# Gate modulation columns moved into the first phase, convolution sums kept in PSUM, PSUM banks redistributed, and weight-split subtractions given to GpSimd

A Trainium2 kernel in Tile, reviewed for correctness before it was run.

## The reference

~~~python
import math
import jax, jax.numpy as jnp
from jax import lax
import numpy as np
D_MODEL = 2048
BATCH = 1
SEQ = 512
DEPTH = 1
D_MIX = D_MODEL
HEAD_DIM = 64
D_ATTN = D_MIX // 2
D_CONV = D_MIX - D_ATTN
N_Q_HEADS = D_ATTN // HEAD_DIM
N_KV_HEADS = 4
GQA_GROUP = N_Q_HEADS // N_KV_HEADS
D_KV = N_KV_HEADS * HEAD_DIM
WINDOW = 128
BLOCK = 128
CONV_WIDTH = 31
CONV_GROUPS = D_CONV // HEAD_DIM
N_BUCKETS = 32
MAX_DISTANCE = 128
LN_EPS = 1e-5
ALPHA = (2.0 * DEPTH) ** 0.25
BETA = (8.0 * DEPTH) ** -0.25
SPLIT_SIZES = (D_ATTN, D_KV, D_KV, D_ATTN, D_CONV, D_CONV, D_CONV)
D_IN = sum(SPLIT_SIZES)
SPLIT_POINTS = [int(s) for s in np.cumsum(SPLIT_SIZES)[:-1]]
kernel_name = "hybrid_conformer_swa_sink_deepnorm_adaln"
def layer_norm(x, g, b):
    xf = x.astype(jnp.float32)
    mu = jnp.mean(xf, axis=-1, keepdims=True)
    var = jnp.mean(jnp.square(xf - mu), axis=-1, keepdims=True)
    y = (xf - mu) * lax.rsqrt(var + LN_EPS)
    return (y * g.astype(jnp.float32) + b.astype(jnp.float32)).astype(x.dtype)
def t5_bucket(dist):
    max_exact = N_BUCKETS // 2
    d = jnp.maximum(dist, 1).astype(jnp.float32)
    large = max_exact + (jnp.log(d / max_exact) / math.log(MAX_DISTANCE / max_exact)
                         * (N_BUCKETS - max_exact)).astype(jnp.int32)
    large = jnp.minimum(large, N_BUCKETS - 1)
    return jnp.where(dist < max_exact, dist, large)
def banded_sink_attention(q, k, v, rel_bias, sinks):
    B, S = q.shape[0], q.shape[1]
    nb = S // BLOCK
    f32 = jnp.float32
    qb = q.astype(f32).reshape(B, nb, BLOCK, N_KV_HEADS, GQA_GROUP, HEAD_DIM)
    kb = k.astype(f32).reshape(B, nb, BLOCK, N_KV_HEADS, HEAD_DIM)
    vb = v.astype(f32).reshape(B, nb, BLOCK, N_KV_HEADS, HEAD_DIM)
    prev = lambda t: jnp.concatenate([jnp.zeros_like(t[:, :1]), t[:, :-1]], axis=1)
    kw = jnp.concatenate([prev(kb), kb], axis=2)
    vw = jnp.concatenate([prev(vb), vb], axis=2)
    scores = jnp.einsum('bnqhgd,bnkhd->bnhgqk', qb, kw) * (HEAD_DIM ** -0.5)
    qi = jnp.arange(BLOCK, dtype=jnp.int32)[:, None]
    kj = jnp.arange(2 * BLOCK, dtype=jnp.int32)[None, :]
    dist = qi + BLOCK - kj
    in_window = (dist >= 0) & (dist < WINDOW)
    bias = rel_bias.astype(f32)[t5_bucket(jnp.maximum(dist, 0))]
    bias = bias.transpose(2, 0, 1).reshape(N_KV_HEADS, GQA_GROUP, BLOCK, 2 * BLOCK)
    key_pos = jnp.arange(nb, dtype=jnp.int32)[:, None] * BLOCK - BLOCK + kj
    valid = in_window[None] & (key_pos[:, None, :] >= 0)
    scores = jnp.where(valid[None, :, None, None], scores + bias, jnp.finfo(f32).min)
    sink = jnp.broadcast_to(sinks.astype(f32).reshape(1, 1, N_KV_HEADS, GQA_GROUP, 1, 1),
                            scores.shape[:-1] + (1,))
    probs = jax.nn.softmax(jnp.concatenate([scores, sink], axis=-1), axis=-1)[..., :-1]
    out = jnp.einsum('bnhgqk,bnkhd->bnqhgd', probs, vw)
    return out.reshape(B, S, N_Q_HEADS * HEAD_DIM).astype(q.dtype)
def conformer_conv(glu_a, glu_b, conv_w, conv_b, ln_g, ln_b, w_pw, b_pw):
    u = glu_a * jax.nn.sigmoid(glu_b)
    u = lax.conv_general_dilated(
        u, conv_w.reshape(CONV_WIDTH, 1, D_CONV).astype(u.dtype),
        window_strides=(1,), padding=[(CONV_WIDTH - 1, 0)],
        dimension_numbers=('NWC', 'WIO', 'NWC'), feature_group_count=D_CONV) + conv_b
    u = jax.nn.silu(layer_norm(u, ln_g, ln_b))
    return u @ w_pw + b_pw
def setup_inputs(seed: int = 0) -> dict:
    key = jax.random.key(seed)
    ks = jax.random.split(key, 20)
    n = jax.random.normal
    f32 = jnp.float32
    x = n(ks[0], (BATCH, SEQ, D_MODEL), f32)
    c = n(ks[1], (BATCH, D_MODEL), f32)
    w_ada = 0.5 * D_MODEL ** -0.5 * n(ks[2], (DEPTH, D_MODEL, 3 * D_MODEL), f32)
    b_ada = 0.01 * n(ks[3], (DEPTH, 3 * D_MODEL), f32)
    col_scale = jnp.ones((D_IN,), f32).at[D_ATTN + D_KV:D_ATTN + 2 * D_KV].set(BETA)
    w_in = D_MODEL ** -0.5 * n(ks[4], (DEPTH, D_MODEL, D_IN), f32) * col_scale
    rel_bias = 0.5 * n(ks[5], (N_BUCKETS, N_Q_HEADS), f32)
    sinks = n(ks[6], (DEPTH, N_Q_HEADS), f32)
    conv_w = CONV_WIDTH ** -0.5 * n(ks[7], (DEPTH, CONV_WIDTH, D_CONV), f32)
    conv_b = 0.01 * n(ks[8], (DEPTH, D_CONV), f32)
    conv_ln_g = 1.0 + 0.01 * n(ks[9], (DEPTH, D_CONV), f32)
    conv_ln_b = 0.01 * n(ks[10], (DEPTH, D_CONV), f32)
    w_pw = BETA * D_CONV ** -0.5 * n(ks[11], (DEPTH, D_CONV, D_CONV), f32)
    b_pw = 0.01 * n(ks[12], (DEPTH, D_CONV), f32)
    w_out = BETA * D_MIX ** -0.5 * n(ks[13], (DEPTH, D_MIX, D_MODEL), f32)
    ln_g = 1.0 + 0.01 * n(ks[14], (DEPTH, D_MODEL), f32)
    ln_b = 0.01 * n(ks[15], (DEPTH, D_MODEL), f32)
    return {"x": x, "c": c, "w_ada": w_ada, "b_ada": b_ada, "w_in": w_in,
            "rel_bias": rel_bias, "sinks": sinks, "conv_w": conv_w, "conv_b": conv_b,
            "conv_ln_g": conv_ln_g, "conv_ln_b": conv_ln_b, "w_pw": w_pw, "b_pw": b_pw,
            "w_out": w_out, "ln_g": ln_g, "ln_b": ln_b}
def reference(x, c, w_ada, b_ada, w_in, rel_bias, sinks, conv_w, conv_b, conv_ln_g,
              conv_ln_b, w_pw, b_pw, w_out, ln_g, ln_b):
    c_act = jax.nn.silu(c)
    for l in range(DEPTH):
        mod = (c_act @ w_ada[l] + b_ada[l])[:, None, :]
        shift, scale, gate = jnp.split(mod, 3, axis=-1)
        h = x * (1.0 + scale) + shift
        proj = h @ w_in[l]
        q, k, v, g_attn, glu_a, glu_b, g_conv = jnp.split(proj, SPLIT_POINTS, axis=-1)
        y_attn = banded_sink_attention(q, k, v, rel_bias, sinks[l]) * jax.nn.silu(g_attn)
        y_conv = conformer_conv(glu_a, glu_b, conv_w[l], conv_b[l], conv_ln_g[l], conv_ln_b[l],
                                w_pw[l], b_pw[l]) * jax.nn.silu(g_conv)
        y = jnp.concatenate([y_attn, y_conv], axis=-1) @ w_out[l]
        x = layer_norm(ALPHA * x + gate * y, ln_g[l], ln_b[l])
    return x
_first_inputs = setup_inputs
def setup_inputs(seed=0):
    import zlib
    import numpy as np
    out = dict(_first_inputs(seed))
    spreads = {}
    factors = {'b_ada': 8.0,
     'rel_bias': 8.0,
     'sinks': 8.0,
     'conv_b': 8.0,
     'conv_ln_g': 8.0,
     'conv_ln_b': 8.0,
     'b_pw': 8.0,
     'ln_g': 5.574,
     'ln_b': 5.499}
    for name, (base, spread) in spreads.items():
        noise = np.random.default_rng([zlib.crc32(name.encode()), seed]).standard_normal(out[name].shape)
        drawn = base * np.exp(spread * noise) if base else spread * noise
        out[name] = __import__('jax').numpy.asarray(drawn.astype(out[name].dtype))
    for name, factor in factors.items():
        out[name] = (out[name] * factor).astype(out[name].dtype)
    return out
_narrow_inputs = setup_inputs
def setup_inputs(seed=0):
    out = dict(_narrow_inputs(seed))
    wider = {'rel_bias': 3.31,
     'sinks': 6.63,
     'conv_ln_g': 12.0,
     'conv_ln_b': 12.0,
     'b_pw': 11.45,
     'ln_g': 6.27,
     'ln_b': 6.27}
    for name, times in wider.items():
        mean = out[name].mean()
        out[name] = (mean + times * (out[name] - mean)).astype(out[name].dtype)
    return out
_drawn_inputs = setup_inputs
def setup_inputs(seed=0):
    import zlib
    import numpy as np
    out = dict(_drawn_inputs(seed))
    spreads = {}
    factors = {}
    for name, (base, spread) in spreads.items():
        noise = np.random.default_rng([zlib.crc32(name.encode()), seed]).standard_normal(out[name].shape)
        drawn = base * np.exp(spread * noise) if base else spread * noise
        out[name] = __import__('jax').numpy.asarray(drawn.astype(out[name].dtype))
    for name, factor in factors.items():
        out[name] = (out[name] * factor).astype(out[name].dtype)
    return out
~~~

## The kernel before

This version passed the check below.

~~~python
import math
from contextlib import ExitStack
import numpy as np
import concourse.bass as bass
import concourse.tile as tile
from concourse import mybir
from concourse.masks import make_identity
F32 = mybir.dt.float32
F32R = mybir.dt.float32r
BF16 = mybir.dt.bfloat16
AF = mybir.ActivationFunctionType
ALU = mybir.AluOpType
PSUM = bass.MemoryType.PSUM
DRAM = bass.MemoryType.DRAM
P = 128
S = 512
D = 2048
NK = D // P
D_ATTN = 1024
D_CONV = 1024
NC8 = D_CONV // P
HD = 64
NKV = 4
GRP = 4
NB = S // P
HALF = S // 2
TAPS = 31
PAD = TAPS - 1
N_BUCKETS = 32
MAX_DISTANCE = 128
EPS = 1e-5
ALPHA = 2.0 ** 0.25
BIG = 3.0e38
C_K = 1024
C_V = 1280
C_GA = 1536
C_A = 2560
C_B = 3584
C_GC = 4608
SM_ADA = 0
SM_CB = 48
SM_LG = 56
SM_LB = 64
SM_PB = 72
SM_CW = 80
SM_N = 80 + 8 * TAPS
N_FIXED = 3
LEAD = 7.0
PART = (2, 4)
N_WARM = 5
N_WARM2 = 2
FIRST_PARTS = 2
WA_BUFS = 4
STAGES = (0, 6, 9)
BUDGET = {"glu": 3.6, "kv": 2.4, "qg": 3.0, "gc": 2.4, "oa": 2.4, "pw": 1.2, "oc": 3.6}
def ab_cols(i):
    return [(C_A + i * P, P), (C_B + i * P, P)]
def plan():
    done = {i: 0 for i in range(N_FIXED, NC8)}
    items, fixed, n_h = [("h", 0)], 0, 1
    dma, pe = 8.5, 11.0
    while n_h < NK:
        item = None
        i = min(done, key=lambda j: (done[j], j))
        n = min(n_h - done[i], PART[1])
        if pe - dma < LEAD:
            if fixed < n_h:
                item, dma, pe = ("fix", fixed), dma + 1.1, max(pe, dma + 2) + 3.9
                fixed += 1
            elif n >= min(PART[0], n_h):
                item, dma, pe = ("rot", i, done[i], n), dma + 0.37 * n, max(pe, dma + 2) + 1.3 * n
                done[i] += n
        if item is None:
            item, dma = ("h", n_h), dma + 6.6
            n_h += 1
        items.append(item)
    items += [("fix", k) for k in range(fixed, NK)]
    rest = sorted(done, key=lambda j: (done[j], j))
    return items + [("rot", i, done[i], NK - done[i]) for i in rest if done[i] < NK]
def parts_of(k0, n):
    m = -(-n // 4)
    cuts = [k0 + n * a // m for a in range(m + 1)]
    return list(zip(cuts[:-1], cuts[1:]))
def w_in_blocks():
    blocks = []
    for item in plan():
        if item[0] == "fix":
            blocks.append((item, item[1], 1, [c for i in range(N_FIXED) for c in ab_cols(i)]))
        elif item[0] == "rot":
            for ka, kb in parts_of(*item[2:]):
                blocks.append((("rot", item[1], ka), ka, kb - ka, ab_cols(item[1])))
    for c in [C_K, C_V] + [x + 256 * j for j in range(NKV) for x in (0, C_GA)] + [C_GC + 256 * j for j in range(4)]:
        for k in range(0, NK, 4):
            blocks.append((("col", c, k), k, 4, [(c, 256)]))
    return blocks
def bucket_runs():
    max_exact = N_BUCKETS // 2
    runs = []
    for d in range(P):
        if d < max_exact:
            b = d
        else:
            big = np.log(np.float32(d) / np.float32(max_exact)) / np.float32(math.log(MAX_DISTANCE / max_exact))
            b = min(max_exact + int(np.float32(big * np.float32(N_BUCKETS - max_exact))), N_BUCKETS - 1)
        if runs and runs[-1][0] == b:
            runs[-1][2] = d + 1
        else:
            runs.append([b, d, d + 1])
    return runs
def build(tc, xT, x, c, wadaT, smalls, win, wpw, wout, relT, sinks, ln_g, ln_b, out):
    nc = tc.nc
    es = ExitStack()
    blocks, off = {}, 0
    for key, k0, n, cols in w_in_blocks():
        width = n * sum(w for _, w in cols)
        blocks[key] = (off, width)
        off += P * width
    pp = es.enter_context(tc.tile_pool(name="pp", bufs=1))
    dram = es.enter_context(tc.tile_pool(name="dram", bufs=1, space=DRAM))
    ones = pp.tile([P, P], F32, name="ones")
    nc.vector.memset(ones, 1.0)
    ones_r = pp.tile([P, P], F32R, name="ones_r")
    nc.vector.tensor_copy(ones_r, ones)
    sm = pp.tile([P, SM_N], F32, name="sm")
    mod = pp.tile([P, 48], F32, name="mod")
    eps = pp.tile([P, 1], F32, name="eps")
    nc.vector.memset(eps, EPS)
    first = pp.tile([P, 1], F32, name="first")
    nc.scalar.activation(first, eps, AF.Silu)
    ident = pp.tile([P, P], F32, name="ident")
    hh = pp.tile([P, NK, S], F32R, name="hh")
    hl = pp.tile([P, NK, S], F32R, name="hl")
    wp = es.enter_context(tc.tile_pool(name="wp", bufs=3, reuse_waits="tile"))
    cvp = es.enter_context(tc.tile_pool(name="cvp", bufs=10, reuse_waits="tile"))
    def split(raw, hi, lo, hi_engine=None):
        nc.scalar.activation(hi, raw, AF.Copy)
        nc.vector.tensor_tensor(lo, raw, hi.bitcast(F32), op=ALU.subtract)
    def load_w(src, off, width, pool=None, space=1024):
        pool = pool or wp
        raw = pool.tile([P, space], F32, name="wr")
        nc.sync.dma_start(raw[:, :width], src[off:off + P * width].rearrange("(p e) -> p e", p=P))
        hi = pool.tile([P, space], F32R, name="wh")
        lo = pool.tile([P, space], F32R, name="wl")
        split(raw[:, :width], hi[:, :width], lo[:, :width])
        return hi, lo
    def mm3(ps, lh, ll, rh, rl, start, stop):
        nc.tensor.matmul(ps, lh, rh, start=start, stop=False)
        nc.tensor.matmul(ps, lh, rl, start=False, stop=False)
        nc.tensor.matmul(ps, ll, rh, start=False, stop=stop)
    def silu_c(pool, psp, tag):
        warm = psp.tile([P, S], F32, name="warm", tag=tag)
        for i in range(N_WARM):
            nc.tensor.matmul(warm[:, :P], ones, ones, start=True, stop=True)
        crow = pool.tile([P, D], F32, name="wa", bufs=WA_BUFS)[0:1, :]
        nc.sync.dma_start(crow, c)
        cb = pool.tile([P, D], F32, name="cb", bufs=1)
        parts = [slice(i * S, (i + 1) * S) for i in range(4)]
        chl = [(hh[0:1, NK - 4 + i, :], hl[0:1, NK - 4 + i, :]) for i in range(4)]
        for part, (hi, lo) in zip(parts, chl):
            split(crow[:, part], hi, lo)
        for part, (hi, lo) in zip(parts, chl):
            ps = psp.tile([P, S], F32, name="psc", tag=tag)
            nc.tensor.matmul(ps, ones_r[0:1, :], hi, start=True, stop=False)
            nc.tensor.matmul(ps, ones_r[0:1, :], lo, start=False, stop=True)
            nc.scalar.activation(cb[:, part], ps, AF.Silu)
        warm = psp.tile([P, S], F32, name="warm", tag=tag)
        for i in range(N_WARM2):
            nc.tensor.matmul(warm[:, :P], ones, cb[:, D - P:], start=True, stop=True)
        return cb
    def ada(pool, cb, js, parts=1):
        wa = [pool.tile([P, D], F32, name="wa", bufs=WA_BUFS) for j in js]
        step = D // parts
        for i in range(parts):
            part = slice(i * step, (i + 1) * step)
            for j, w in zip(js, wa):
                junk = pool.tile([P, D], BF16, name="junk", bufs=1)
                nc.sync.dma_start(w[:, part], wadaT[j * P:(j + 1) * P, part])
                first = sm[:, SM_ADA + j:SM_ADA + j + 1] if i == 0 else mod[:, j:j + 1]
                nc.vector.tensor_tensor_reduce(junk[:, part], w[:, part], cb[:, part], 1.0, first, ALU.mult, ALU.add,
                                               mod[:, j:j + 1])
    glu = {}
    ph1 = ExitStack()
    p1 = ph1.enter_context(tc.tile_pool(name="p1", bufs=2))
    ps1 = ph1.enter_context(tc.tile_pool(name="ps1", bufs=2, space=PSUM))
    fixed = [ps1.tile([P, S], F32, name=f"fix{t}", bufs=1) for t in range(2 * N_FIXED)]
    cb = silu_c(p1, ps1, "rot")
    nc.sync.dma_start(sm, smalls)
    acc = {(i, t): p1.tile([P, S], F32, name=f"acc{i}_{t}", bufs=1) for i in range(N_FIXED, NC8) for t in range(2)}
    def chunk(k):
        ada(p1, cb, (NK + k, k), FIRST_PARTS if k == 0 else 1)
        xt = p1.tile([P, S], F32, name="xt")
        nc.sync.dma_start(xt, xT[k * P:(k + 1) * P, :])
        s1 = p1.tile([P, 1], F32, name="s1")
        nc.vector.tensor_scalar_add(s1, mod[:, NK + k:NK + k + 1], 1.0)
        h = p1.tile([P, S], F32, name="h")
        nc.scalar.activation(hh[:, k, :], xt, AF.Identity, bias=mod[:, k:k + 1], scale=s1)
        nc.scalar.activation(h, xt, AF.Identity, bias=mod[:, k:k + 1], scale=s1)
        nc.vector.tensor_tensor(hl[:, k, :], h, hh[:, k, :].bitcast(F32), op=ALU.subtract)
    def fix(k):
        wh, wl = load_w(win, *blocks["fix", k], p1, N_FIXED * 256)
        for t in range(2 * N_FIXED):
            cs = slice(t * P, (t + 1) * P)
            mm3(fixed[t], wh[:, cs], wl[:, cs], hh[:, k, :], hl[:, k, :], k == 0, k == NK - 1)
    def new_u():
        u = cvp.tile([P, PAD + S], F32, name="u")
        nc.gpsimd.memset(u[:, :PAD], 0.0)
        return u
    def rot(i, k0, n):
        ps = [ps1.tile([P, S], F32, name="rot") for _ in range(2)]
        for ka, kb in parts_of(k0, n):
            wh, wl = load_w(win, *blocks["rot", i, ka])
            for t in range(2):
                for k in range(ka, kb):
                    o = (k - ka) * 256 + t * P
                    mm3(ps[t], wh[:, o:o + P], wl[:, o:o + P], hh[:, k, :], hl[:, k, :], k == k0, k == k0 + n - 1)
        for t in (0, 1):
            if k0 == 0:
                nc.scalar.activation(acc[i, t], ps[t], AF.Copy)
            else:
                nc.vector.tensor_tensor(acc[i, t], ps[t], acc[i, t], op=ALU.add)
        if k0 + n == NK:
            make_u(i, acc[i, 0], acc[i, 1])
    def make_u(i, a, b):
        sig = p1.tile([P, S], F32, name="sig", bufs=1)
        nc.scalar.activation(sig, b, AF.Sigmoid)
        glu[i] = new_u()
        nc.vector.tensor_tensor(glu[i][:, PAD:], a, sig, op=ALU.mult)
    cv = {}
    def conv_steps():
        for i0 in range(0, NC8, 2):
            for j in range(TAPS):
                for i in (i0, i0 + 1):
                    w = sm[:, SM_CW + i * TAPS + j:SM_CW + i * TAPS + j + 1]
                    if j == 0:
                        cv[i] = cvp.tile([P, PAD + S], F32, name="cv", tag="u")
                        nc.vector.tensor_scalar(cv[i][:, :S], glu[i][:, :S], w, sm[:, SM_CB + i:SM_CB + i + 1],
                                                op0=ALU.mult, op1=ALU.add)
                    else:
                        nc.vector.scalar_tensor_tensor(cv[i][:, :S], glu[i][:, j:j + S], w, cv[i][:, :S],
                                                       op0=ALU.mult, op1=ALU.add)
                    yield 0.6
    conv = conv_steps()
    def take(gen, budget):
        while budget > 0:
            cost = next(gen, None)
            if cost is None:
                return
            budget -= cost
    for item in plan():
        {"h": chunk, "fix": fix, "rot": rot}[item[0]](*item[1:])
        if item == ("fix", NK - 1):
            for i in range(N_FIXED):
                make_u(i, fixed[2 * i], fixed[2 * i + 1])
        if NC8 - N_FIXED > 0 and 0 in glu:
            take(conv, BUDGET["glu"])
    ph1.close()
    def chain(*gens):
        for g in gens:
            yield from g
    ys = es.enter_context(tc.tile_pool(name="ys", bufs=1, reuse_waits="tile"))
    y = ys.tile([P, 8, S], F32, name="y", tag="y")
    sgc = [ys.tile([P, 4, S], F32, name="sgc0", tag="sgc0")]
    p2s = ExitStack()
    ps2 = es.enter_context(tc.tile_pool(name="ps2", bufs=3, space=PSUM, reuse_waits="tile"))
    p2 = p2s.enter_context(tc.tile_pool(name="p2", bufs=2, reuse_waits="tile"))
    make_identity(nc, ident)
    rel = p2.tile([16, N_BUCKETS], F32, name="rel", bufs=1)
    nc.sync.dma_start(rel, relT)
    ext = p2.tile([16, 384], F32, name="e")
    nc.vector.memset(ext, BIG)
    for b, d0, d1 in bucket_runs():
        nc.vector.tensor_scalar_mul(ext[:, P + d0:P + d1], rel[:, b:b + 1].to_broadcast([16, d1 - d0]), -1.0)
    ext_d = dram.tile([16, 384], F32, name="ext_d")
    nc.sync.dma_start(ext_d, ext)
    nsink = p2.tile([P, 16], F32, name="nsink", bufs=1)
    nc.sync.dma_start(nsink, sinks.to_broadcast([P, 16]))
    nc.vector.tensor_scalar_mul(nsink, nsink, -1.0)
    def project(c0, evac, budget, new_ps, gen=None, after=None, between=lambda: None):
        ps = [new_ps() for _ in range(2)]
        for k0 in range(0, NK, 4):
            wh, wl = load_w(win, *blocks["col", c0, k0])
            for t in range(2):
                between()
                for kk in range(4):
                    o = kk * 256 + t * P
                    mm3(ps[t], wh[:, o:o + P], wl[:, o:o + P], hh[:, k0 + kk, :], hl[:, k0 + kk, :],
                        k0 + kk == 0, k0 + kk == NK - 1)
            take(gen or conv, budget)
            if after:
                after(k0)
        for t in range(2):
            evac(t, ps[t])
    def prj():
        return ps2.tile([P, S], F32, name="prj")
    kh = p2.tile([P, NKV, S], F32R, name="kh", bufs=1)
    kl = p2.tile([P, NKV, S], F32R, name="kl", bufs=1)
    def k_out(t, ps):
        for r in range(2):
            j = 2 * t + r
            src = ps[r * HD:(r + 1) * HD, :]
            for o in range(2):
                dst = slice(o * HD, (o + 1) * HD)
                nc.scalar.activation(kh[dst, j, :], src, AF.Copy)
                nc.vector.tensor_tensor(kl[dst, j, :], src, kh[dst, j, :].bitcast(F32), op=ALU.subtract)
    project(C_K, k_out, BUDGET["kv"], prj)
    vhl = p2.tile([P, NB, NKV, 2, HD], F32R, name="vhl", bufs=1)
    vps = [ps2.tile([P, S], F32, name="att", bufs=5) for _ in range(NB)]
    for k0 in range(0, NK, 4):
        wh, wl = load_w(win, *blocks["col", C_V, k0])
        for n in range(NB):
            for kk in range(4):
                k = k0 + kk
                ts_ = slice(n * P, (n + 1) * P)
                ws = slice(kk * 256, (kk + 1) * 256)
                mm3(vps[n][:, :256], hh[:, k, ts_], hl[:, k, ts_], wh[:, ws], wl[:, ws], k == 0, k == NK - 1)
        take(conv, BUDGET["kv"])
    for n in range(NB):
        split(vps[n][:, :256].rearrange("p (j d) -> p j d", j=NKV), vhl[:, n, :, 0, :], vhl[:, n, :, 1, :])
    def attention(j, qs, sg, nb, n):
        blk = slice(n * P, (n + 1) * P)
        nh = min(n, 1) + 1
        nkeys = nh * P
        k0 = max(0, n - 1) * P
        heads = slice(GRP * j, GRP * (j + 1))
        kept = {}
        def scores():
            e = kept["e"] = p2.tile([P, GRP, 2 * P + 1], F32, name="e")
            least = p2.tile([P, GRP], F32, name="least")
            total = p2.tile([P, GRP], F32, name="total")
            nc.gpsimd.tensor_copy(e[:, :, nkeys], nsink[:, heads])
            for hp in range(2):
                sp = ps2.tile([P, S], F32, name="att", bufs=5)
                for r in range(2):
                    hd = 2 * hp + r
                    o = sp[:, r * 256:(r + 1) * 256]
                    nc.tensor.matmul(o, qs[hd][:, blk], kh[:, j, k0:k0 + 256], start=r == 0, stop=False,
                                     skip_group_check=True)
                    nc.tensor.matmul(o, qs[hd][:, blk], kl[:, j, k0:k0 + 256], start=False, stop=r == 1,
                                     skip_group_check=True)
                for r in range(2):
                    hd = 2 * hp + r
                    nc.vector.tensor_tensor_reduce(e[:, hd, :nkeys], sp[:, r * 256:r * 256 + nkeys],
                                                   nb[:, hd, nkeys - 1::-1] if nkeys < 256 else nb[:, hd, ::-1], 1.0,
                                                   nsink[:, GRP * j + hd:GRP * j + hd + 1], ALU.add, ALU.min,
                                                   least[:, hd:hd + 1])
            for hd in range(GRP):
                nc.scalar.activation(e[:, hd, :nkeys + 1], e[:, hd, :nkeys + 1], AF.Exp, bias=least[:, hd:hd + 1],
                                     scale=-1.0, accum_out=total[:, hd:hd + 1])
            nc.vector.reciprocal(total, total)
            for hd in range(GRP):
                nc.scalar.activation(e[:, hd, :nkeys], e[:, hd, :nkeys], AF.Copy, scale=total[:, hd:hd + 1])
        def transposes():
            kept["p"] = []
            for half in range(nh):
                pt = ps2.tile([P, S], F32, name="att", bufs=5)
                for hd in range(GRP):
                    nc.tensor.transpose(pt[:, hd * P:(hd + 1) * P], kept["e"][:, hd, half * P:(half + 1) * P], ident)
                pth = p2.tile([P, S], F32R, name="pth")
                ptl = p2.tile([P, S], F32R, name="ptl")
                split(pt, pth, ptl)
                kept["p"].append((pth, ptl))
        def values():
            pv = ps2.tile([P, S], F32, name="att", bufs=5)
            for half, (pth, ptl) in enumerate(kept["p"]):
                v = vhl[:, n - nh + 1 + half, j, :, :]
                nc.tensor.matmul(pv, v.rearrange("p a d -> p (a d)"), pth, start=half == 0, stop=False,
                                 skip_group_check=True)
                nc.tensor.matmul(pv[:HD, :], v[:, 0, :], ptl, start=False, stop=half == nh - 1, skip_group_check=True)
            low = p2.tile([HD, S], F32, name="low", bufs=1)
            nc.scalar.activation(low, pv[HD:, :], AF.Copy)
            nc.vector.tensor_tensor(pv[:HD, :], pv[:HD, :], low, op=ALU.add)
            pv4 = pv.rearrange("p (e r q) -> p e r q", e=2, r=2)
            for r in range(2):
                rows = slice(r * HD, (r + 1) * HD)
                nc.vector.tensor_tensor(y[rows, 2 * j:2 * j + 2, blk], pv4[:HD, :, r, :], sg[rows, :, blk],
                                        op=ALU.mult)
        return scores, transposes, values
    stages = {}
    hook = [0]
    def between():
        for f in stages.pop(hook[0], []):
            f()
        hook[0] += 1
    for j in range(NKV):
        qs = [p2.tile([P, S], F32R, name="qs", bufs=8) for _ in range(GRP)]
        def q_out(t, ps):
            for r in range(2):
                dst, rows = qs[2 * t + r], slice(r * HD, (r + 1) * HD)
                other = slice((1 - r) * HD, (2 - r) * HD)
                nc.scalar.activation(dst[rows, :], ps[rows, :], AF.Copy, scale=-(HD ** -0.5))
                nc.vector.scalar_tensor_tensor(dst[other, :], ps[rows, :], -(HD ** -0.5), dst[rows, :].bitcast(F32),
                                               op0=ALU.mult, op1=ALU.subtract)
        sg = p2.tile([P, 2, S], F32, name="sg")
        def g_out(t, ps):
            nc.scalar.activation(sg[:, t, :], ps, AF.Silu)
        nb = p2.tile([P, GRP, 256], F32, name="nb")
        nc.sync.dma_start(nb, bass.AP(tensor=ext_d.tensor, offset=ext_d.offset + GRP * j * 384 + 1,
                                      ap=[[1, P], [384, GRP], [1, 256]]))
        go = between if j else lambda: None
        project(256 * j, q_out, BUDGET["qg"], prj, between=go)
        project(C_GA + 256 * j, g_out, BUDGET["qg"], prj, between=go)
        for n in range(NB):
            for f, at in zip(attention(j, qs, sg, nb, n), STAGES):
                stages.setdefault(hook[0] + 4 * n + at, []).append(f)
    def gc_out(j):
        def f(t, ps):
            nc.scalar.activation(sgc[j // 2][:, 2 * (j % 2) + t, :], ps, AF.Silu)
        return f
    for j in range(2):
        project(C_GC + 256 * j, gc_out(j), BUDGET["qg"], prj, between=between)
    while stages:
        between()
    p2s.close()
    pz = es.enter_context(tc.tile_pool(name="pz", bufs=1, reuse_waits="tile"))
    z = pz.tile([P, NB, D], F32, name="z")
    sgc.append(pz.tile([P, 4, S], F32, name="sgc1", tag="sgc1"))
    lns = ExitStack()
    pl = lns.enter_context(tc.tile_pool(name="pl", bufs=1, reuse_waits="tile"))
    def att():
        return ps2.tile([P, S], F32, name="att", bufs=5)
    def quad(n):
        return [att() for _ in range(4)] if n % 2 else [prj() for _ in range(3)] + [att()]
    def colsum(src):
        ps = att()
        nc.tensor.matmul(ps, ones, src, start=True, stop=True)
        return ps
    def norm_steps():
        t = 0.6
        tot = pl.tile([P, S], F32, name="tot")
        tot2 = pl.tile([P, S], F32, name="tot2")
        for i in range(0, NC8, 2):
            for j, acc_t in ((i, tot), (i + 1, tot2)):
                if i == 2:
                    nc.vector.tensor_tensor(acc_t, cv[j - 2][:, :S], cv[j][:, :S], op=ALU.add)
                elif i > 2:
                    nc.vector.tensor_tensor(acc_t, acc_t, cv[j][:, :S], op=ALU.add)
                yield t
        nc.vector.tensor_tensor(tot, tot, tot2, op=ALU.add)
        yield t
        ps = colsum(tot)
        for i in range(NC8):
            nc.vector.scalar_tensor_tensor(cv[i][:, :S], ps, -1.0 / D_CONV, cv[i][:, :S], op0=ALU.mult, op1=ALU.add)
            yield t
            if i < 2:
                sq = (tot, tot2)[i]
                nc.scalar.activation(sq, cv[i][:, :S], AF.Square)
            else:
                sq = pl.tile([P, S], F32, name="sq", bufs=2)
                nc.scalar.activation(sq, cv[i][:, :S], AF.Square)
                acc_t = (tot, tot2)[i % 2]
                nc.vector.tensor_tensor(acc_t, acc_t, sq, op=ALU.add)
                yield t
        nc.vector.tensor_tensor(tot, tot, tot2, op=ALU.add)
        yield t
        ps = colsum(tot)
        nc.scalar.activation(tot, ps, AF.Sqrt, bias=eps, scale=1.0 / D_CONV)
        rs = pl.tile([P, S], F32, name="rs")
        va = tot2
        nc.vector.tensor_scalar(va, ps, 1.0 / D_CONV, EPS, op0=ALU.mult, op1=ALU.add)
        yield t
        nc.vector.reciprocal(rs, tot)
        yield 3.3
        nc.vector.tensor_tensor(va, va, rs, op=ALU.mult)
        yield t
        nc.vector.scalar_tensor_tensor(va, va, -0.5, rs, op0=ALU.mult, op1=ALU.mult)
        yield t
        nc.vector.scalar_tensor_tensor(rs, va, 1.5, rs, op0=ALU.add, op1=ALU.mult)
        yield t
        yield None
        for i in range(NC8):
            ci = cv[i][:, :S]
            nc.vector.tensor_tensor(ci, ci, rs, op=ALU.mult)
            yield t
            nc.scalar.activation(ci, ci, AF.Silu, bias=sm[:, SM_LB + i:SM_LB + i + 1],
                                 scale=sm[:, SM_LG + i:SM_LG + i + 1])
            split(ci, hh[:, 8 + i, :], hl[:, 8 + i, :])
            yield t
    def gate_steps():
        cb = pl.tile([P, D], F32, name="cb")
        nc.sync.dma_start(cb, c.to_broadcast([P, D]))
        nc.scalar.activation(cb, cb, AF.Silu)
        for j in range(2 * NK, 3 * NK):
            m = mod[:, j:j + 1]
            for half in range(2):
                hs = slice(half * S * 2, (half + 1) * S * 2)
                wa = pl.tile([P, 2 * S], F32, name="wa", bufs=3)
                nc.sync.dma_start(wa, wadaT[j * P:(j + 1) * P, hs])
                junk = pl.tile([P, 2 * S], BF16, name="junk")
                first = sm[:, SM_ADA + j:SM_ADA + j + 1]
                dst = mod[:, j:j + 1]
                nc.vector.tensor_tensor_reduce(junk, wa, cb[:, hs], 1.0, dst if half else first, ALU.mult, ALU.add,
                                               dst)
                yield 1.2
    norm, gate_gen = norm_steps(), gate_steps()
    def upto_none(gen):
        for cost in gen:
            if cost is None:
                return
            yield cost
    def y_split(k0):
        if k0 < 8:
            for k in range(k0, k0 + 4):
                split(y[:, k, :], hh[:, k, :], hl[:, k, :])
    fill = chain(conv, upto_none(norm))
    for j in range(2, 4):
        project(C_GC + 256 * j, gc_out(j), BUDGET["gc"], prj, fill, y_split if j == 3 else None)
    take(fill, 1000)
    def w_out_block(n, kp):
        return load_w(wout, (n * 8 + kp) * P * 1024, 1024)
    def w_out_mms(ps, t, lh, ll, wh, wl, kp, first, last):
        ts_ = slice(t * P, (t + 1) * P)
        for kk in range(2):
            k = 2 * kp + kk
            ws = slice(kk * S, (kk + 1) * S)
            mm3(ps, lh(k)[:, ts_], ll(k)[:, ts_], wh[:, ws], wl[:, ws], first and kk == 0, last and kk == 1)
    fill = chain(norm, gate_gen)
    for n in range(4):
        cs = slice(n * S, (n + 1) * S)
        ps = quad(n)
        for kp in range(4):
            wh, wl = w_out_block(n, kp)
            for t in range(NB):
                w_out_mms(ps[t], t, lambda k: hh[:, k, :], lambda k: hl[:, k, :], wh, wl, kp, kp == 0, kp == 3)
            take(fill, BUDGET["oa"])
        for t in range(NB):
            nc.scalar.activation(z[:, t, cs], ps[t], AF.Copy)
    take(fill, 1000)
    lns.close()
    p5 = es.enter_context(tc.tile_pool(name="p5", bufs=1, reuse_waits="tile"))
    gate = p5.tile([P, D], F32, name="gate")
    ych = ys.tile([P, 8, S], F32R, name="ych", tag="y")
    ycl = p5.tile([P, 8, S], F32R, name="ycl")
    stats = p5.tile([P, NB, D // HALF, 6], F32, name="stats")
    mv = p5.tile([P, NB, 4], F32, name="mv")
    def small(name):
        return cvp.tile([P, PAD + S], F32, name=name, tag="u")
    def residual_steps():
        for n in range(4):
            ps = att()
            dh = p5.tile([P, S], F32R, name="dh")
            dl = p5.tile([P, S], F32R, name="dl")
            for i in range(4):
                m = 2 * NK + 4 * n + i
                di = slice(i * P, (i + 1) * P)
                nc.scalar.activation(dh[:, di], ident, AF.Copy, scale=mod[:, m:m + 1])
                nc.vector.scalar_tensor_tensor(dl[:, di], ident, mod[:, m:m + 1], dh[:, di].bitcast(F32),
                                               op0=ALU.mult, op1=ALU.subtract)
                yield 0.2
            nc.tensor.matmul(ps, ones_r, dh, start=True, stop=False)
            nc.tensor.matmul(ps, ones_r, dl, start=False, stop=True)
            nc.scalar.activation(gate[:, n * S:(n + 1) * S], ps, AF.Copy)
        for n in range(4):
            cs = slice(n * S, (n + 1) * S)
            for t in range(NB):
                xs = small("xs")
                nc.sync.dma_start(xs[:, :S], x[t * P:(t + 1) * P, cs])
                nc.vector.tensor_tensor(z[:, t, cs], z[:, t, cs], gate[:, cs], op=ALU.mult)
                yield 0.6
                nc.vector.scalar_tensor_tensor(z[:, t, cs], xs[:, :S], ALPHA, z[:, t, cs], op0=ALU.mult, op1=ALU.add)
                yield 0.6
    fill = residual_steps()
    for o in range(4):
        ps = [prj() for _ in range(2)]
        for k0 in range(0, NC8, 4):
            wh, wl = load_w(wpw, (o * 2 + k0 // 4) * P * 1024, 1024)
            for t in range(2):
                for kk in range(4):
                    w0 = kk * 256 + t * P
                    k = k0 + kk
                    mm3(ps[t], wh[:, w0:w0 + P], wl[:, w0:w0 + P], hh[:, 8 + k, :], hl[:, 8 + k, :], k == 0,
                        k == NC8 - 1)
            take(fill, BUDGET["pw"])
        for t in range(2):
            i = 2 * o + t
            yc = small("yc")[:, :S]
            nc.vector.scalar_tensor_tensor(yc, ps[t], sm[:, SM_PB + i:SM_PB + i + 1], sgc[i // 4][:, i % 4, :],
                                           op0=ALU.add, op1=ALU.mult)
            split(yc, ych[:, i, :], ycl[:, i, :])
    lg = ys.tile([P, D], F32, name="lg", tag="sgc0")
    lb = pz.tile([P, D], F32, name="lb", tag="sgc1")
    nc.sync.dma_start(lg, ln_g.to_broadcast([P, D]))
    nc.sync.dma_start(lb, ln_b.to_broadcast([P, D]))
    def yh(k):
        return ych[:, k - 8, :]
    def yl(k):
        return ycl[:, k - 8, :]
    def add_out(ps, t, n, part=slice(0, S)):
        cs = slice(n * S + part.start, n * S + part.stop)
        gy = small("gy")[:, :part.stop - part.start]
        nc.vector.tensor_tensor(gy, ps, gate[:, cs], op=ALU.mult)
        nc.vector.tensor_tensor(z[:, t, cs], z[:, t, cs], gy, op=ALU.add)
        for i in range(cs.start // HALF, cs.stop // HALF):
            nc.vector.bn_stats(stats[:, t, i, :], z[:, t, i * HALF:(i + 1) * HALF])
    def late_block(n, kp):
        raw = wp.tile([P, 1024], F32, name="wr")
        off = (n * 8 + kp) * P * 1024
        nc.sync.dma_start(raw, wout[off:off + P * 1024].rearrange("(p e) -> p e", p=P))
        ks = slice((n - 2) * 8 + 2 * (kp - 4), (n - 2) * 8 + 2 * (kp - 4) + 2)
        split(raw.rearrange("p (a b) -> p a b", a=2), hh[:, ks, :], hl[:, ks, :])
    late = [(n, kp) for n in (2, 3) for kp in range(4, 8)]
    for n in range(2):
        ps = quad(n)
        for kp in range(4, 8):
            wh, wl = w_out_block(n, kp)
            for t in range(NB):
                w_out_mms(ps[t], t, yh, yl, wh, wl, kp, kp == 4, kp == 7)
            take(fill, BUDGET["oc"])
            late_block(*late.pop(0))
        for t in range(NB):
            add_out(ps[t], t, n)
    take(fill, 1000)
    for t in range(NB):
        ts_ = slice(t * P, (t + 1) * P)
        for n in (2, 3):
            parts = [slice(0, HALF), slice(HALF, S)] if (t, n) == (NB - 1, 3) else [slice(0, S)]
            for part in parts:
                ps = (att() if n == 2 else prj())[:, :part.stop - part.start]
                for k in range(8):
                    kw = (n - 2) * 8 + k
                    mm3(ps, ych[:, k, ts_], ycl[:, k, ts_], hh[:, kw, part], hl[:, kw, part], k == 0, k == 7)
                add_out(ps, t, n, part)
        nc.vector.bn_aggr(mv[:, t, 0:2], stats[:, t, :, :])
        nc.scalar.activation(mv[:, t, 2:3], mv[:, t, 1:2], AF.Sqrt, bias=eps)
        for m in range(4):
            ms = slice(m * S, (m + 1) * S)
            nc.vector.scalar_tensor_tensor(z[:, t, ms], z[:, t, ms], mv[:, t, 0:1], lg[:, ms],
                                           op0=ALU.subtract, op1=ALU.mult)
        nc.vector.reciprocal(mv[:, t, 3:4], mv[:, t, 2:3])
        for m in range(4):
            ms = slice(m * S, (m + 1) * S)
            nc.vector.scalar_tensor_tensor(z[:, t, ms], z[:, t, ms], mv[:, t, 3:4], lb[:, ms],
                                           op0=ALU.mult, op1=ALU.add)
            nc.sync.dma_start(out[ts_, ms], z[:, t, ms])
    es.close()
def laid_out(x, c, w_ada, b_ada, w_in, rel_bias, sinks, conv_w, conv_b, conv_ln_g, conv_ln_b, w_pw, b_pw, w_out,
             ln_g, ln_b):
    x, w_in = np.asarray(x)[0], np.asarray(w_in)[0]
    cols = lambda v, n: np.asarray(v)[0].reshape(n, P).T
    cw = np.asarray(conv_w)[0].T.reshape(NC8, P, TAPS).transpose(1, 0, 2).reshape(P, NC8 * TAPS)
    smalls = np.concatenate([cols(b_ada, 48), cols(conv_b, 8), cols(conv_ln_g, 8), cols(conv_ln_b, 8), cols(b_pw, 8),
                             cw], axis=1)
    parts = []
    for _, k0, n, cs in w_in_blocks():
        rows = w_in[k0 * P:(k0 + n) * P]
        rows = np.concatenate([rows[:, a:a + w] for a, w in cs], axis=1)
        parts.append(rows.reshape(n, P, -1).transpose(1, 0, 2).ravel())
    pw = np.asarray(w_pw)[0].reshape(2, 4, P, 4, 256).transpose(3, 0, 2, 1, 4)
    wo = np.asarray(w_out)[0].reshape(8, 2, P, 4, S).transpose(3, 0, 2, 1, 4)
    return {
        "xT": x.T, "x": x, "c": np.asarray(c), "wadaT": np.asarray(w_ada)[0].T, "smalls": smalls,
        "win": np.concatenate(parts), "wpw": pw.ravel(), "wout": wo.ravel(), "relT": np.asarray(rel_bias).T,
        "sinks": np.asarray(sinks), "ln_g": np.asarray(ln_g), "ln_b": np.asarray(ln_b),
    }
def kernel(**inputs):
    import concourse.bacc as bacc
    from concourse.bass_utils import run_bass_kernel_spmd
    nc = bacc.Bacc("TRN2", target_bir_lowering=False, num_devices=1, dynamic_dma_scratch_size=1024)
    arrays, args = {}, []
    for name, a in laid_out(**inputs).items():
        a = np.ascontiguousarray(a)
        arrays[f"in_{name}"] = a
        args.append(nc.dram_tensor(f"in_{name}", a.shape, mybir.dt.from_np(a.dtype), kind="ExternalInput").ap())
    args.append(nc.dram_tensor("out_0", (S, D), F32, kind="ExternalOutput").ap())
    with tile.TileContext(nc, schedule_with_timeline_sim=True) as tc:
        build(tc, *args)
    r = run_bass_kernel_spmd(nc, [arrays], core_ids=[0])
    return r.results[0]["out_0"].reshape(1, S, D)
~~~

## The change

The change relieves the Vector engine in the middle of the kernel. The sixteen gate columns of the adaLN modulation are now computed while the last `rot` items of phase 1 run, which reuses `cb` and removes `gate_steps`. The depthwise convolution starts after phase 1 and keeps its running sums in two PSUM banks, writing SBUF only at the last tap. To pay for those banks, `att` drops from five to three and the V projection packs two blocks per bank, while GpSimd does the low-part subtraction of the projection weights.

~~~diff
--- before.py
+++ after.py
@@ -44,8 +44,9 @@
 SM_PB = 72
 SM_CW = 80
 SM_N = 80 + 8 * TAPS
 N_FIXED = 3
+N_ATT = 3
 LEAD = 7.0
 PART = (2, 4)
 N_WARM = 5
 N_WARM2 = 2
@@ -131,18 +132,18 @@
     hh = pp.tile([P, NK, S], F32R, name="hh")
     hl = pp.tile([P, NK, S], F32R, name="hl")
     wp = es.enter_context(tc.tile_pool(name="wp", bufs=3, reuse_waits="tile"))
     cvp = es.enter_context(tc.tile_pool(name="cvp", bufs=10, reuse_waits="tile"))
-    def split(raw, hi, lo, hi_engine=None):
+    def split(raw, hi, lo, engine=None):
         nc.scalar.activation(hi, raw, AF.Copy)
-        nc.vector.tensor_tensor(lo, raw, hi.bitcast(F32), op=ALU.subtract)
-    def load_w(src, off, width, pool=None, space=1024):
+        (engine or nc.vector).tensor_tensor(lo, raw, hi.bitcast(F32), op=ALU.subtract)
+    def load_w(src, off, width, pool=None, space=1024, engine=None):
         pool = pool or wp
         raw = pool.tile([P, space], F32, name="wr")
         nc.sync.dma_start(raw[:, :width], src[off:off + P * width].rearrange("(p e) -> p e", p=P))
         hi = pool.tile([P, space], F32R, name="wh")
         lo = pool.tile([P, space], F32R, name="wl")
-        split(raw[:, :width], hi[:, :width], lo[:, :width])
+        split(raw[:, :width], hi[:, :width], lo[:, :width], engine)
         return hi, lo
     def mm3(ps, lh, ll, rh, rl, start, stop):
         nc.tensor.matmul(ps, lh, rh, start=start, stop=False)
         nc.tensor.matmul(ps, lh, rl, start=False, stop=False)
@@ -226,34 +227,42 @@
         glu[i] = new_u()
         nc.vector.tensor_tensor(glu[i][:, PAD:], a, sig, op=ALU.mult)
     cv = {}
     def conv_steps():
+        sums = {}
         for i0 in range(0, NC8, 2):
             for j in range(TAPS):
                 for i in (i0, i0 + 1):
                     w = sm[:, SM_CW + i * TAPS + j:SM_CW + i * TAPS + j + 1]
                     if j == 0:
+                        sums[i] = ps2.tile([P, S], F32, name="cva", bufs=2)
+                        nc.vector.tensor_scalar(sums[i], glu[i][:, :S], w, sm[:, SM_CB + i:SM_CB + i + 1],
+                                                op0=ALU.mult, op1=ALU.add)
+                        continue
+                    if j == TAPS - 1:
                         cv[i] = cvp.tile([P, PAD + S], F32, name="cv", tag="u")
-                        nc.vector.tensor_scalar(cv[i][:, :S], glu[i][:, :S], w, sm[:, SM_CB + i:SM_CB + i + 1],
-                                                op0=ALU.mult, op1=ALU.add)
-                    else:
-                        nc.vector.scalar_tensor_tensor(cv[i][:, :S], glu[i][:, j:j + S], w, cv[i][:, :S],
-                                                       op0=ALU.mult, op1=ALU.add)
+                    dst = cv[i][:, :S] if j == TAPS - 1 else sums[i]
+                    nc.vector.scalar_tensor_tensor(dst, glu[i][:, j:j + S], w, sums[i], op0=ALU.mult, op1=ALU.add)
                     yield 0.6
     conv = conv_steps()
     def take(gen, budget):
         while budget > 0:
             cost = next(gen, None)
             if cost is None:
                 return
             budget -= cost
+    gates = iter(range(2 * NK, 3 * NK))
+    def gate_cols(n):
+        for j, _ in zip(gates, range(n)):
+            ada(p1, cb, (j,))
     for item in plan():
         {"h": chunk, "fix": fix, "rot": rot}[item[0]](*item[1:])
         if item == ("fix", NK - 1):
             for i in range(N_FIXED):
                 make_u(i, fixed[2 * i], fixed[2 * i + 1])
-        if NC8 - N_FIXED > 0 and 0 in glu:
-            take(conv, BUDGET["glu"])
+        if 0 in glu:
+            gate_cols(3)
+    gate_cols(NK)
     ph1.close()
     def chain(*gens):
         for g in gens:
             yield from g
@@ -274,12 +283,12 @@
     nc.sync.dma_start(ext_d, ext)
     nsink = p2.tile([P, 16], F32, name="nsink", bufs=1)
     nc.sync.dma_start(nsink, sinks.to_broadcast([P, 16]))
     nc.vector.tensor_scalar_mul(nsink, nsink, -1.0)
-    def project(c0, evac, budget, new_ps, gen=None, after=None, between=lambda: None):
+    def project(c0, evac, budget, new_ps, gen=None, after=None, between=lambda: None, engine=nc.gpsimd):
         ps = [new_ps() for _ in range(2)]
         for k0 in range(0, NK, 4):
-            wh, wl = load_w(win, *blocks["col", c0, k0])
+            wh, wl = load_w(win, *blocks["col", c0, k0], engine=engine)
             for t in range(2):
                 between()
                 for kk in range(4):
                     o = kk * 256 + t * P
@@ -303,20 +312,23 @@
                 nc.scalar.activation(kh[dst, j, :], src, AF.Copy)
                 nc.vector.tensor_tensor(kl[dst, j, :], src, kh[dst, j, :].bitcast(F32), op=ALU.subtract)
     project(C_K, k_out, BUDGET["kv"], prj)
     vhl = p2.tile([P, NB, NKV, 2, HD], F32R, name="vhl", bufs=1)
-    vps = [ps2.tile([P, S], F32, name="att", bufs=5) for _ in range(NB)]
+    vps = [ps2.tile([P, 2, 256], F32, name="att", bufs=N_ATT) for _ in range(NB // 2)]
     for k0 in range(0, NK, 4):
-        wh, wl = load_w(win, *blocks["col", C_V, k0])
+        wh, wl = load_w(win, *blocks["col", C_V, k0], engine=nc.gpsimd)
         for n in range(NB):
+            o = vps[n // 2][:, n % 2, :]
             for kk in range(4):
                 k = k0 + kk
                 ts_ = slice(n * P, (n + 1) * P)
                 ws = slice(kk * 256, (kk + 1) * 256)
-                mm3(vps[n][:, :256], hh[:, k, ts_], hl[:, k, ts_], wh[:, ws], wl[:, ws], k == 0, k == NK - 1)
+                for a, b, first, last in ((hh, wh, True, False), (hh, wl, False, False), (hl, wh, False, True)):
+                    nc.tensor.matmul(o, a[:, k, ts_], b[:, ws], start=first and k == 0 and n % 2 == 0,
+                                     stop=last and k == NK - 1 and n % 2 == 1, skip_group_check=True)
         take(conv, BUDGET["kv"])
     for n in range(NB):
-        split(vps[n][:, :256].rearrange("p (j d) -> p j d", j=NKV), vhl[:, n, :, 0, :], vhl[:, n, :, 1, :])
+        split(vps[n // 2][:, n % 2, :].rearrange("p (j d) -> p j d", j=NKV), vhl[:, n, :, 0, :], vhl[:, n, :, 1, :])
     def attention(j, qs, sg, nb, n):
         blk = slice(n * P, (n + 1) * P)
         nh = min(n, 1) + 1
         nkeys = nh * P
@@ -328,9 +340,9 @@
             least = p2.tile([P, GRP], F32, name="least")
             total = p2.tile([P, GRP], F32, name="total")
             nc.gpsimd.tensor_copy(e[:, :, nkeys], nsink[:, heads])
             for hp in range(2):
-                sp = ps2.tile([P, S], F32, name="att", bufs=5)
+                sp = ps2.tile([P, S], F32, name="att", bufs=N_ATT)
                 for r in range(2):
                     hd = 2 * hp + r
                     o = sp[:, r * 256:(r + 1) * 256]
                     nc.tensor.matmul(o, qs[hd][:, blk], kh[:, j, k0:k0 + 256], start=r == 0, stop=False,
@@ -351,17 +363,17 @@
                 nc.scalar.activation(e[:, hd, :nkeys], e[:, hd, :nkeys], AF.Copy, scale=total[:, hd:hd + 1])
         def transposes():
             kept["p"] = []
             for half in range(nh):
-                pt = ps2.tile([P, S], F32, name="att", bufs=5)
+                pt = ps2.tile([P, S], F32, name="att", bufs=N_ATT)
                 for hd in range(GRP):
                     nc.tensor.transpose(pt[:, hd * P:(hd + 1) * P], kept["e"][:, hd, half * P:(half + 1) * P], ident)
                 pth = p2.tile([P, S], F32R, name="pth")
                 ptl = p2.tile([P, S], F32R, name="ptl")
                 split(pt, pth, ptl)
                 kept["p"].append((pth, ptl))
         def values():
-            pv = ps2.tile([P, S], F32, name="att", bufs=5)
+            pv = ps2.tile([P, S], F32, name="att", bufs=N_ATT)
             for half, (pth, ptl) in enumerate(kept["p"]):
                 v = vhl[:, n - nh + 1 + half, j, :, :]
                 nc.tensor.matmul(pv, v.rearrange("p a d -> p (a d)"), pth, start=half == 0, stop=False,
                                  skip_group_check=True)
@@ -416,11 +428,12 @@
     sgc.append(pz.tile([P, 4, S], F32, name="sgc1", tag="sgc1"))
     lns = ExitStack()
     pl = lns.enter_context(tc.tile_pool(name="pl", bufs=1, reuse_waits="tile"))
     def att():
-        return ps2.tile([P, S], F32, name="att", bufs=5)
+        return ps2.tile([P, S], F32, name="att", bufs=N_ATT)
     def quad(n):
-        return [att() for _ in range(4)] if n % 2 else [prj() for _ in range(3)] + [att()]
+        last = ps2.tile([P, S], F32, name="cva", bufs=2)
+        return [att() if n % 2 else prj() for _ in range(3)] + [last]
     def colsum(src):
         ps = att()
         nc.tensor.matmul(ps, ones, src, start=True, stop=True)
         return ps
@@ -474,25 +487,9 @@
             nc.scalar.activation(ci, ci, AF.Silu, bias=sm[:, SM_LB + i:SM_LB + i + 1],
                                  scale=sm[:, SM_LG + i:SM_LG + i + 1])
             split(ci, hh[:, 8 + i, :], hl[:, 8 + i, :])
             yield t
-    def gate_steps():
-        cb = pl.tile([P, D], F32, name="cb")
-        nc.sync.dma_start(cb, c.to_broadcast([P, D]))
-        nc.scalar.activation(cb, cb, AF.Silu)
-        for j in range(2 * NK, 3 * NK):
-            m = mod[:, j:j + 1]
-            for half in range(2):
-                hs = slice(half * S * 2, (half + 1) * S * 2)
-                wa = pl.tile([P, 2 * S], F32, name="wa", bufs=3)
-                nc.sync.dma_start(wa, wadaT[j * P:(j + 1) * P, hs])
-                junk = pl.tile([P, 2 * S], BF16, name="junk")
-                first = sm[:, SM_ADA + j:SM_ADA + j + 1]
-                dst = mod[:, j:j + 1]
-                nc.vector.tensor_tensor_reduce(junk, wa, cb[:, hs], 1.0, dst if half else first, ALU.mult, ALU.add,
-                                               dst)
-                yield 1.2
-    norm, gate_gen = norm_steps(), gate_steps()
+    norm = norm_steps()
     def upto_none(gen):
         for cost in gen:
             if cost is None:
                 return
@@ -502,9 +499,9 @@
             for k in range(k0, k0 + 4):
                 split(y[:, k, :], hh[:, k, :], hl[:, k, :])
     fill = chain(conv, upto_none(norm))
     for j in range(2, 4):
-        project(C_GC + 256 * j, gc_out(j), BUDGET["gc"], prj, fill, y_split if j == 3 else None)
+        project(C_GC + 256 * j, gc_out(j), BUDGET["gc"], prj, fill, y_split if j == 3 else None, engine=nc.vector)
     take(fill, 1000)
     def w_out_block(n, kp):
         return load_w(wout, (n * 8 + kp) * P * 1024, 1024)
     def w_out_mms(ps, t, lh, ll, wh, wl, kp, first, last):
@@ -512,9 +509,9 @@
         for kk in range(2):
             k = 2 * kp + kk
             ws = slice(kk * S, (kk + 1) * S)
             mm3(ps, lh(k)[:, ts_], ll(k)[:, ts_], wh[:, ws], wl[:, ws], first and kk == 0, last and kk == 1)
-    fill = chain(norm, gate_gen)
+    fill = norm
     for n in range(4):
         cs = slice(n * S, (n + 1) * S)
         ps = quad(n)
         for kp in range(4):
~~~

## The check

The check is the build for the chip, then a run in the instruction-level simulator with its race detector on. The run must end, and the outputs must be finite and agree with the reference within bounds. The ways it can end:

A. it passes
B. a data race: two accesses to the same memory (SBUF, PSUM or DRAM) that nothing orders, a PSUM bank conflict among them
C. a semaphore race: a wait that different increments can meet, or an increment or clear that is not ordered with a wait and can change what the wait sees
D. deadlock or hang: instructions wait on each other for ever, whether the build finds the cycle, the simulator stops, or the run times out
E. NaN or inf turns up in an output or on the way
F. wrong values: finite, but they differ from the reference by more than the check allows
G. a read of memory that was never written or still holds another tile's data, or an access out of bounds
H. the build refuses the kernel: no space, an operand or instruction that the hardware rules do not allow, or a check of the builder such as low-precision accumulation
I. the chip stops the program with an error

## The review, before the run

**PSUM budget.** `ps1` holds 6 fixed + 2 `rot` = 8 banks and closes before `ps2` is written. `ps2` holds `prj` 3 + `att` 3 + `cva` 2 = 8. It fits.

**`att` with three slots.** Each attention stage allocates and drains its `att` tiles inside the same stage: two `sp`, at most two `pt`, one `pv`. The V projection holds two. Both `colsum` tiles come before the `yield None`, so they are finished before `quad`. `quad(1)` holds all three. In the `oc` loop that is safe only if `residual_steps` no longer asks for `att`. Its gate part costs 16 × 0.2 = 3.2, and the `pw` loop offers 8 × 1.2. No slot cycle.

**`cva`.** One pair of sums is live at a time, and the pair is drained into `cv` at tap 30. `quad` takes a `cva` tile only after `take(fill, 1000)` has exhausted the convolution. `scalar_tensor_tensor(dst, glu, w, sums[i])` has one PSUM tensor input and fp32 output, both legal. Skipping the yield at tap 0 is harmless.

**`cvp` slots.** Eight `glu` + two `cv` = 10. Later `cv` pairs take the slots of finished `glu` tiles.

**Packed V banks.** `start` is set only for `k == 0` and even `n`. The Trainium skill's PSUM page says such a start clears the written bits of the whole bank over the quadrants written. The odd block's first matmul therefore overwrites columns 256–511. Matmuls on one bank stay in order, as the existing `scores` code already relies on.

**GpSimd subtraction.** `raw`, `hi` and `lo` are all SBUF tiles. PSUM sources still go through `split` with the default Vector engine.

**Late binding.** `conv_steps` names `ps2`, which is created later, but the generator is first advanced in `project(C_K, ...)`. That is fine.

**Gate columns: least trust.** The removed `gate_steps` visited every `j` in 32..47. The replacement is:

`gates = iter(range(2 * NK, 3 * NK))`
`for j, _ in zip(gates, range(n)):`

`zip` asks its first iterator first. After `n` pairs it draws one more value from `gates`, finds `range(n)` empty, and drops that value.

`("fix", 15)` always falls in the tail of `plan()`, because the planning loop stops when `n_h` reaches 16. All five `rot` rows still have work left, since `done[i]` is at most 15. So `gate_cols(3)` runs six times:

- call 1 computes 32, 33, 34 and loses 35;
- call 2 computes 36, 37, 38 and loses 39;
- call 3 computes 40, 41, 42 and loses 43;
- call 4 computes 44, 45, 46 and loses 47;
- later calls, and the closing `gate_cols(NK)`, find `gates` exhausted.

Only 12 of 16 columns reach `ada`. Nothing else writes `mod[:, 35]`, `39`, `43` or `47`. `mod` lives in the one-buffer pool `pp`, is never memset, and has no earlier tenant, so those columns keep the simulator's NaN fill.

`residual_steps` reads them with `m = 2 * NK + 4 * n + i` at `i == 3`, in `activation(dh[:, di], ident, AF.Copy, scale=mod[:, m:m + 1])`. NaN times the identity is NaN even where the identity is 0. So `dh[:, 384:512]` and `dl` are NaN, as are the last 128 columns of each 512-column gate block.

`z` is multiplied by `gate`, and the final layer norm spreads the NaN over every row of the output. Tile sees `mod` as a written tile with a slot, so the missing columns create no build error, race or deadlock.

The root is a read of never-written bytes. Because such memory is filled with NaN rather than refused, the first report is most likely a non-finite value in the gate. A checker that names the uninitialised read itself would make it G.

Chances: A 2, B 1, C 0.5, D 1.5, E 52, F 2, G 38, H 2.5, I 0.5.

Forecast: E.

## The result

The version read memory that it had not written, or went out of bounds.

~~~text
RuntimeError: Attempt to read data for sbuf tensor mod_65 (id: 9) accessed memory that's uninitialized
~~~

## The repair

A later version passed the same check. Against the failing version:

~~~diff
--- before.py
+++ after.py
@@ -252,7 +252,7 @@
             budget -= cost
     gates = iter(range(2 * NK, 3 * NK))
     def gate_cols(n):
-        for j, _ in zip(gates, range(n)):
+        for _, j in zip(range(n), gates):
             ada(p1, cb, (j,))
     for item in plan():
         {"h": chunk, "fix": fix, "rot": rot}[item[0]](*item[1:])
~~~

## Why

The fault is in the loop that hands out the gate columns. `gates = iter(range(2 * NK, 3 * NK))` is one shared iterator over 32 to 47, and `for j, _ in zip(gates, range(n)):` draws from it.

`zip` asks its arguments from left to right. After `n` full pairs it asks `gates` once more, gets a column, then asks `range(n)`, finds it empty, and discards the column. Each call that ends because `range(n)` runs out therefore loses one column.

The number of calls follows from `plan()`. The planning loop runs while `n_h < NK`, so inside it `fixed < n_h` allows at most `("fix", 14)`, and no `rot` row gets past 15. `("fix", NK - 1)` is the last of the trailing `fix` items, and all five `rot` rows (3 to 7) follow it.

`0 in glu` first becomes true at `("fix", NK - 1)`. So `gate_cols(3)` is called six times:

- The first call computes 32, 33, 34 and loses 35.
- The second computes 36, 37, 38 and loses 39.
- The third computes 40, 41, 42 and loses 43.
- The fourth computes 44, 45, 46 and loses 47.
- The fifth and sixth calls, and `gate_cols(NK)`, find `gates` exhausted.

For columns 32 to 47 the only writer of `mod` is `ada`, through the last argument of its `tensor_tensor_reduce`, `mod[:, j:j + 1]`. Nothing fills `mod` beforehand, so four columns are never written.

Their readers are in `residual_steps`, where `m = 2 * NK + 4 * n + i`. With `n == 0` and `i == 3`, `m` is 35, and `nc.scalar.activation(dh[:, di], ident, AF.Copy, scale=mod[:, m:m + 1])` reads it. That is the first unwritten column in code order. The tool reports the read on `mod_65` as "memory that's uninitialized". The build did not object, and other columns of the same tile had been written.

The repair changes one line to `for _, j in zip(range(n), gates):`. Now `range(n)` is asked first, and when it is empty `gates` is not advanced. Five calls compute 32 to 46. The sixth computes 47, then draws a value from `range(3)`, finds `gates` exhausted, and drops only that counter value. All sixteen columns reach `ada`.

This cures the fault: the missing values are computed, and no fill has been added to hide the read. The later version passed the same check, values included.

That one line is the whole difference. The PSUM redistribution, the `cva` sums, the packed V banks and the GpSimd subtraction are unchanged in the passing version and have nothing to do with the failure. The early gate computation stays as well; what was wrong in it was the way it drew its columns.

The message names neither the column nor the instruction. That the reader was the activation at `m == 35` is inferred from the code.

## On a chip

It would do harm on a chip, because the missing columns are a matter of the program and not of the checker. The multiplication would use whatever bytes SBUF held, so four of the sixteen 128-column slices of `gate` would come from values the kernel never computed, and the final layer norm would spread any error in them through each row's statistics. This rests on the code; a chip was not run, and nothing shown says what those bytes would hold.

## The review in hindsight

The review named the cause exactly, down to the lost columns 35, 39, 43 and 47, but chose E instead of G. The deciding step was the sentence "`zip` asks its first iterator first", followed by the count of six calls from `plan()`.

The step that went wrong is "Because such memory is filled with NaN rather than refused, the first report is most likely a non-finite value in the gate." It took it, without support in the printed text, that the simulator does not refuse such a read, though it kept G open as the second choice. The tool message shows that the read itself is refused.

The order of events in the code pointed the same way. `scale=mod[:, m:m + 1]` has to be read before any NaN can appear in `dh`, so a check on reads fires before one on results. Since the review had already called the root a read of never-written bytes, G was the letter its own analysis described.

Its other findings, such as the PSUM count of 3 + 3 + 2 banks, the packed V banks and the late binding of `ps2`, agree with the passing version, which keeps those lines.

## What to carry to other kernels

When a change replaces a plain loop with a shared iterator consumed in batches, write out which items each call takes. `zip(shared, range(n))` discards one item per call that fills its batch while `shared` still has items, and `zip(range(n), shared)` does not.

Then match every index that readers use against the indices actually written, column by column, because a tile that is mostly written can build and still hold unwritten columns. When a kernel reads bytes that nothing has written, this check may name the read itself, as it did here, before any NaN that follows.
